# A change to a kernel

A Trainium2 kernel in raw Bass. Each change is traced through the code before it is run; then its result is given, and at the end why.

## The inputs

From the reference program:

~~~python
D_MODEL = 1024
BATCH = 1
SEQ = 512
DEPTH = 2
N_A_LAYERS = DEPTH // 2
N_B_LAYERS = DEPTH - N_A_LAYERS
LRU_WIDTH = D_MODEL * 3 // 2
LRU_BLOCKS = 16
LRU_BLOCK_W = LRU_WIDTH // LRU_BLOCKS
CONV_WIDTH = 4
LRU_C = 8.0
N_Q_HEADS = 16
N_KV_HEADS = 2
GROUP = N_Q_HEADS // N_KV_HEADS
HEAD_DIM = 64
ATT_WIDTH = N_Q_HEADS * HEAD_DIM
WINDOW = 128
BLOCK = 128
EPS = 1e-6
DEPTH_2 = 1
GRID_W = 64
A_HEADS = D_MODEL // (2 * HEAD_DIM)
A_KV_HEADS = A_HEADS // 4
A_WINDOW = 128
A_BLOCK = 128
B_HEADS = D_MODEL // (2 * HEAD_DIM)
B_KH_MAX = 8
B_KW = 16
D_FF = 4 * D_MODEL
A_WIDTH = A_HEADS * HEAD_DIM
A_KV_WIDTH = A_KV_HEADS * HEAD_DIM
B_WIDTH = B_HEADS * HEAD_DIM
IN_WIDTH = A_WIDTH + 2 * A_KV_WIDTH + 3 * B_WIDTH + 2 * D_MODEL
_drawn_inputs = setup_inputs
def setup_inputs(seed=0):
    out = dict(first_inputs(seed))
    for name, value in second_inputs(seed + 1).items():
        if name != "x":
            out[name + "_2"] = value
    return out
def setup_inputs(seed=0):
    import zlib
    import numpy as np
    out = dict(_drawn_inputs(seed))
    spreads = {}
    factors = {'a_norm_g': 5.0,
     'a_gate_r_b': 8.0,
     'a_gate_i_b': 8.0,
     'kv_norm_g': 8.0,
     'k_norm_g': 8.0,
     'b_norm_g': 8.0,
     'q_norm_g': 8.0,
     'sinks': 27.527,
     'norm_mix_2': 8.0,
     'b_gate_2': 200.0,
     'sink_2': 8.0,
     'rpb_2': 43.338,
     'norm_mlp_2': 25.368,
     'norm_final_2': 22.863}
    for name, (base, spread) in spreads.items():
        noise = np.random.default_rng([zlib.crc32(name.encode()), seed]).standard_normal(out[name].shape)
        drawn = base * np.exp(spread * noise) if base else spread * noise
        out[name] = __import__('jax').numpy.asarray(drawn.astype(out[name].dtype))
    for name, factor in factors.items():
        out[name] = (out[name] * factor).astype(out[name].dtype)
    return out
~~~

## The kernel

This version passes the check below. Parts that the changes do not touch are left out, as marked.

~~~python
import concourse.bass as bass
from concourse import mybir
from contextlib import ExitStack
import numpy as np
F = mybir.dt.float32
R = mybir.dt.float32r
ACT = mybir.ActivationFunctionType
ALU = mybir.AluOpType
S = 512
D = 1024
KD = 8
# ... lines 12 to 20 stand in the diff
PAR_N = 0
for _n, _w in [("a_g", 8), ("kv_g", 8), ("b_g", 8), ("mix_g", 8), ("mlp_g", 8), ("fin_g", 8), ("cw", 48), ("cb", 12),
               ("br", 12), ("bi", 12), ("lam", 12), ("bg", 16), ("gq", 1), ("gk", 1), ("sinks", 16), ("sink2", 8)]:
    PAR[_n] = (PAR_N, PAR_N + _w)
    PAR_N += _w
CST = {}
CST_N = 0
for _n, _w in [("ident", 128), ("ones", 128), ("perm", 128), ("D1", 256), ("D2", 384),
               ("qs1", 8), ("qs2", 4), ("eps", 1), ("hind", 2)]:
    CST[_n] = (CST_N, CST_N + _w)
    CST_N += _w
SL1 = [2.0 ** (-0.5 * (h + 1)) for h in range(16)]
SL2 = [2.0 ** (-1.0 * (h + 1)) for h in range(8)]
HBR, HBI, P4, N4, HBG, NSK, NSK2, GQ8, TMP = 0, 12, 24, 36, 48, 64, 80, 88, 96
class Stream:
    def __init__(self, e):
        self.e, self.had = e, {}
    def wait_ge(self, sem, value):
        if self.had.get(id(sem), 0) < value:
            self.had[id(sem)] = value
            self.e.wait_ge(sem, value)
def merge(lanes):
    heads = []
    for n, lane in enumerate(lanes):
        tick = next(lane, None)
        if tick is not None:
            heads.append((tick, n, lane))
    while heads:
# ... lines 49 to 53 left out
class Chunks:
    def __init__(self):
        self.tiles, self.of, self.bank, self.frees, self.evicted, self.before = [], [], {}, {}, {}, {}
        self.end, self.ring, self.at, self.n_dve, self.n_act, self.user = {}, 7, 0, 0, 0, {}
    def take(self, name):
        b = self.at % self.ring
        self.at = b + 1
        self.bank[name], self.before[name], self.user[b] = b, self.user.get(b), name
# ... lines 62 to 122 left out
        ch.one(("z", c), KD)
    for j in range(KD):
        ch.one(("z", 18 + j), KD)
        ch.one(("pa", j), 4)
    ch.one(("z", 26), KD)
    ch.one(("z", 27), KD)
    ch.ring = 7
    for j in range(KD):
        ch.one(("pb", j), 4)
        if j < 6:
            ch.one(("z", 28 + j), KD)
    ch.seq([("wc", j) for j in range(KD)], KD, 4, 7)
    for hf in range(2):
        ch.seq([("up", hf, c) for c in range(16)], KD, 2, 7)
        ch.seq([("dn", hf, j) for j in range(KD)], 16, 4, 13)
    return ch
def build(nc, xT, wst, par, cst, sel, nbias, out):
    ctx = ExitStack()
    with ctx:
        def sem(n):
            return ctx.enter_context(nc.semaphore(n))
        def sb(n, shape, dt=F, c=ctx):
            return c.enter_context(nc.sbuf_tensor(n, shape, dt))
        def f32(ap):
            return ap.bitcast(F)
        ch = gemm_plan()
        n_tiles = len(ch.tiles)
        assert n_tiles == wst.shape[0] * UT, (n_tiles, wst.shape)
# ... lines 151 to 158 stand in the diff
        sq = [sb(f"sq{i}", [128, S])[:, :] for i in range(2)]
        ssq = sb("ssq", [128, S])[:, :]
        drv = sb("drv", [128, 160])
        stat = sb("stat", [128, 4, 8])
        rs4 = sb("rs4", [128, 5])
        xgh = sb("xgh", [128, KD, S], R)
        xgl = sb("xgl", [128, KD, S], R)
        bank = [ctx.enter_context(nc.psum_tensor(f"ps{i}", [128, 512], F))[:, :] for i in range(8)]
        SB, TB, PV, NB = (3, 4), (5, 6), 7, 7
        ph = ExitStack()
        xsh_t = sb("xsh", [128, 4, S], R, ph)
        xsl_t = sb("xsl", [128, 4, S], R, ph)
        ub = [sb(f"ub{i}", [128, S + 4], F, ph) for i in range(2)]
        xs = [sb(f"xs{i}", [128, S], F, ph)[:, :] for i in range(5)]
        sg = [sb(f"sg{i}", [128, S], F, ph)[:, :] for i in range(3)]
        aa = [sb(f"aa{i}", [128, S], F, ph)[:, :] for i in range(3)]
        cc = [sb(f"cc{i}", [128, S], F, ph)[:, :] for i in range(3)]
        gu_a, th_a, trr = (sb(n, [128, S], F, ph)[:, :] for n in ("gu", "th", "trr"))
        tii = [sb(f"tii{i}", [128, S], F, ph)[:, :] for i in range(2)]
        qq = [sb(f"qq{i}", [128, S], F, ph)[:, :] for i in range(2)]
        yh_t = sb("yh", [128, 12, S], R, ph)
        yl_t = sb("yl", [128, 12, S], R, ph)
        ph.close()
        ph = ExitStack()
        y2h = sb("y2h", [128, KD, S], R, ph)
        y2l = sb("y2l", [128, KD, S], R, ph)
        selt = sb("selt", [128, 640], F, ph)
        q1 = sb("q1", [128, KD, S], F, ph)
# ... lines 187 to 198 left out
        yah = sb("yah", [128, 4, S], R, ph)
        yal = sb("yal", [128, 4, S], R, ph)
        ybh = sb("ybh", [128, 4, S], R, ph)
        ybl = sb("ybl", [128, 4, S], R, ph)
        gu_c = [sb("gu3", [128, S], F, ph)[:, :], sq[1]]
        th_c = [sb(f"th3{i}", [128, S], F, ph)[:, :] for i in range(2)]
        qa = sb("qa", [128, 4, S], F, ma)
        kea = sb("kea", [128, 4, S], F, ma)
        Va = sb("Va", [128, NBLK, 128], F, ma)
        ma.close()
        mg = sb("mg", [128, KD, S], F, ph)
        sb("va_pad", [128, 512], F, ph)
        bst = [sb(f"bst{i}", [128, 2, 256], F, qk) for i in range(2)]
        Pt2 = [sb(f"Pt2{i}", [128, 384], F, qk)[:, :] for i in range(8)]
        PT2 = [sb(f"PT2{i}", [128, S], F, qk)[:, :] for i in range(3)]
        rstd8 = sb("rstd8", [128, S], F, qk)[:, :]
        qb = sb("qb", [128, 4, S], F, qk)
        kb_t = sb("kb", [128, 8, S], F, qk)
        Vb = sb("Vb", [128, NBLK, S], F, qk)
        qk.close()
        mh = sb("mh", [128, KD, S], R, ph)
        ml = sb("ml", [128, KD, S], R, ph)
        ph.close()
        ph = ExitStack()
        fh = sb("fh", [128, 16, S], R, ph)
        fl = sb("fl", [128, 16, S], R, ph)
        rl = [sb(f"rl{i}", [128, S], F, ph)[:, :] for i in range(2)]
        f2 = [sb(f"f2{i}", [128, S], F, ph)[:, :] for i in range(2)]
        ot = sb("ot", [128, KD, S], F, ph)
        NP = 2
        xf = sb("xf", [128, NP, S], F, ph)
        ph.close()
        raw_in = [sem(f"raw_in{i}") for i in range(NRAW)]
        x_in = [sem(f"x_in{i}") for i in range(5)]
        par_in, cst_in, sel_in = (sem(n) for n in ("par_in", "cst_in", "sel_in"))
        bias_in = [sem(f"bias_in{i}") for i in range(2)]
        out_done = sem("out_done")
        tile_done, nsum_done, nb_done = sem("tile_done"), sem("nsum_done"), sem("nb_done")
        hsum_done, hturn_done, spread_done, perm_done = (sem(n) for n in ("hsum_done", "hturn_done", "spread_done", "perm_done"))
        vturn_done, score_done, turn_done, prod_done = (sem(n) for n in ("vturn_done", "score_done", "turn_done", "prod_done"))
        hi_done, xh_done, kvh_done, sq_done, rt_done, rstd_done = (
            sem(n) for n in ("hi_done", "xh_done", "kvh_done", "sq_done", "rt_done", "rstd_done"))
        exp_lam, ci_done, xsh_done, th_done, gate_read, a_done, t_done, q2_done, c_done, yh_done = (
            sem(n) for n in ("exp_lam", "ci_done", "xsh_done", "th_done", "gate_read", "a_done", "t_done", "q2_done",
                             "c_done", "yh_done"))
        hrt_done, qr_done, v_done, exp_done, es1_done, pta_done, o_done = (
            sem(n) for n in ("hrt_done", "qr_done", "v_done", "exp_done", "es1_done", "pta_done", "o_done"))
        rstd8_done, y2h_done, gt_done, mh_done, fsq_done, fh_done, xf_done = (
            sem(n) for n in ("rstd8_done", "y2h_done", "gt_done", "mh_done", "fsq_done", "fh_done", "xf_done"))
        lo_done, xl_done, kvl_done, odd_done, rcp_done, diag_done, drv_done, ev_done = (
            sem(n) for n in ("lo_done", "xl_done", "kvl_done", "odd_done", "rcp_done", "diag_done", "drv_done", "ev_done"))
        conv_done = [sem(f"conv_done{i}") for i in range(2)]
        xsl_done, silu_done, ix_done, c2_done, scan_done, y_done = (
            sem(n) for n in ("xsl_done", "silu_done", "ix_done", "c2_done", "scan_done", "y_done"))
        hrcp_done, qn_done, ke_done, bias_done, es0_done, es2_done, rd_done, ptd_done = (
            sem(n) for n in ("hrcp_done", "qn_done", "ke_done", "bias_done", "es0_done", "es2_done", "rd_done", "ptd_done"))
        silu2_done, y2_done, y2l_done, ka_done, kb_done, qb_done, ol_done, mb_done, ml_done, fl_done, fin_done = (
            sem(n) for n in ("silu2_done", "y2_done", "y2l_done", "ka_done", "kb_done", "qb_done", "ol_done", "mb_done",
                             "ml_done", "fl_done", "fin_done"))
        u0_done, sum_done, b_done, yl_done, zero_done, nrm_done, fin2_done = (
            sem(n) for n in ("u0_done", "sum_done", "b_done", "yl_done", "zero_done", "nrm_done", "fin2_done"))
        def P_(n, i=None, j=None):
# ... lines 261 to 272 left out
        def blk(n):
            return slice(n * 128, n * 128 + 128)
        A_X = end["silu", 11] + 1
        A_END = end["wa", 7] + 1
        B_X = end["bq", 15] + 1
        B_END = end["wb", 7] + 1
        C_X = end["z", 33] + 1
        C_END = end["wc", 7] + 1
        STARTS = [0, A_END, B_END, C_END]
        DRV_ALL = 8
        ev_at, last = {}, 0.0
        for name in sorted(end, key=lambda n: end[n]):
            if name[0] not in ("gr", "gi"):
                last = max(end[name] + 1.2, last + 0.7, 20.0 if name[0] in ("conv", "silu") else 0.0)
                if name[0] == "conv" and name[1] > 1:
                    last = max(last, ev_at["conv", name[1] - 2] + 4.1)
                if name[0] == "silu" and name[1]:
                    last = max(last, ev_at["silu", name[1] - 1] + 2.2)
                ev_at[name] = last
        def ev_no(name):
            return ch.frees[name][1]
        V_NO = {("v1",): 1, ("va",): 2, ("vt", 0): 3, ("vt", 1): 4, ("vt", 2): 5, ("vt", 3): 6}
        def wait_bank(q, name):
            p = ch.before[name]
            if p is None:
                return
            if p[0] == "vt":
                q.wait_ge(v_done, V_NO[p])
            elif p[0] in ("gr", "gi"):
# ... lines 302 to 309 stand in the diff
            for n in range(NBLK):
                k0 = max(0, n - 1)
                for p in range(2):
                    jobs.append(dict(kind="s", g=g, n=n, p=p, k0=k0, nk=n + 1 - k0))
        for n in range(NBLK):
            k0, k1 = max(0, n - 1), min(NBLK, n + 2)
            for p in range(2):
                jobs.append(dict(kind="w", n=n, p=p, k0=k0, nk=k1 - k0))
        for h in range(8):
            jobs.append(dict(kind="n", h=h, p=h % 2, k0=0, nk=2))
        for m, job in enumerate(jobs):
            first = {"s": 0, "w": 16, "n": 24}[job["kind"]]
            job["no"], job["first"], job["t0"] = m, first, t_no
            t_no += job["nk"]
        SETS = {"s": (0, 16, 406.0, 0.655), "w": (16, 24, 602.0, 1.22), "n": (24, 32, 697.0, 1.6)}
        def plan_steps(kind):
            a, z, tick, step = SETS[kind]
            todo = []
            for n in range(a, z + (2 if kind == "s" else 1)):
                sc = [("score", n, i) for i in range(4)] if n < z else []
                tu = [("turn", n - 1, kb) for kb in range(jobs[n - 1]["nk"])] if n > a and n - 1 < z else []
                pr = [("prod", n - 1, kb) for kb in range(jobs[n - 1]["nk"])] if n > a and n - 1 < z else []
                if kind == "s":
                    pr = [("prod", n - 2, kb) for kb in range(jobs[n - 2]["nk"])] if n - 2 >= a else []
                    for s in (pr[0:1], sc[0:2], pr[1:2], tu[0:1], sc[2:4], tu[1:2]):
                        todo.extend(s)
                    continue
                early = pr[0:1] if len(tu) > 3 else []
# ... lines 338 to 361 left out
        def grid_inner(ap):
            return ap.rearrange("p (r c) -> p r c", r=8)[:, :, 8:56].rearrange("p r (b c) -> p b r c", b=3)
        def grid_keys(ap):
            return ap.rearrange("p (r b c) -> p b r c", r=8, b=4)
        def key_block(i, kb):
            return (i + kb) if i < 3 else 3 * kb
        def keys(job):
            return slice(job["k0"] * 128, (job["k0"] + job["nk"]) * 128)
        NORM_AT = [13.5, 347.5, 555.5, 955.5, 4000.0]
        HEAD_CHUNKS = [("kv", 0), ("bq", 0), ("bq", 1), ("bq", 2), ("bq", 3), ("bq", 4), ("bq", 5), ("bq", 6), ("bq", 7)]
        HEAD_U = [qu[0]] + [q1[:, c, :] for c in range(8)]
        def head_tick(i):
            return ev_at[HEAD_CHUNKS[i]]
        HEADS = [(HEAD_U[0:5], bank[PV], 10, head_tick(4) + 5.0), (HEAD_U[5:9], bank[2], 8, head_tick(8) + 5.0)]
        SUMS = {1: "wa", 2: "wb", 3: "wc"}
        def gate_tick(c):
            return end["gi", c] + 1.2
        def root_tick(g):
            return gate_tick(3 * g + 2) + 5.0
        def scan_tick(c):
            g, m = c // 3, c % 3
            return root_tick(g) + 3.5 + (6.0 if g < 3 else 3.5) * m
        def y_tick(c):
            done = [step_at["prod", m, jobs[m]["nk"] - 1] for m in (7, 15)]
            return max(ev_at["bq", 8 + c] + 2.4, done[c // 4] + 1.4 + 1.1 * (c % 4))
        block = ctx.enter_context(nc.Block())
        @block.sync
        def _(e):
# ... lines 390 to 399 stand in the diff
                e.dma_start(part[:, :], par).then_inc(par_in, 16)
                yield -59.5
                for i, (k0, k1) in enumerate(((1, 2), (2, 4), (4, 6), (6, 8))):
                    e.dma_start(xt[:, k0:k1, :], xT[:, k0:k1, :]).then_inc(x_in[i + 1], 16)
                yield -58.5
                e.dma_start(cstt[:, :], cst).then_inc(cst_in, 16)
                yield end["wa", 0]
                q.wait_ge(yl_done, 12)
                e.dma_start(selt[:, :], sel).then_inc(sel_in, 16)
            def biases():
                for h in range(8):
                    yield end["z", 7] if h < 2 else step_at["score", 24 + h - 2, 3] + 1.0
                    if h >= 2:
                        q.wait_ge(bias_done, 4 * (24 + h - 2) + 4)
                    q.wait_ge(tile_done, B_END)
                    e.dma_start(bst[h % 2][:, :, :], nbias[h]).then_inc(bias_in[h % 2], 16)
            def stores():
                yield 5000
                for n, j in enumerate(range(NP, KD)):
                    q.wait_ge(fin_done, n + 1)
                    e.dma_start(out[:, j, :], ot[:, j, :]).then_inc(out_done, 16)
                q.wait_ge(out_done, 16 * KD)
            merge([weights(), starts(), biases(), stores()])
        @block.tensor
        def _(e):
            q = Stream(e)
            def x_ready(s, k):
                q.wait_ge(xh_done, 8 * s + k + 1)
# ... lines 428 to 444 left out
                    q.wait_ge(kvh_done, k + 1)
                    q.wait_ge(kvl_done, k + 1)
                    return y2h[:, k, :], y2l[:, k, :]
                if kind == "bq":
                    return x_ready(1, k)
                if kind == "wb":
                    q.wait_ge(y2h_done, k + 1)
                    q.wait_ge(y2l_done, k + 1)
                    return y2h[:, k, :], y2l[:, k, :]
                if kind == "z":
                    return x_ready(2, k)
                if kind == "pa":
                    q.wait_ge(o_done, 8 + 4)
                    q.wait_ge(ol_done, 4)
                    return yah[:, k, :], yal[:, k, :]
                if kind == "pb":
                    q.wait_ge(o_done, 8 + 4 + k + 1)
                    q.wait_ge(ol_done, 4 + k + 1)
                    return ybh[:, k, :], ybl[:, k, :]
                if kind == "wc":
                    q.wait_ge(mh_done, k + 1)
                    q.wait_ge(ml_done, k + 1)
                    return mh[:, k, :], ml[:, k, :]
                if kind == "up":
                    return x_ready(3, k)
                q.wait_ge(fh_done, 16 * name[1] + k + 1)
                q.wait_ge(fl_done, 16 * name[1] + k + 1)
                return fh[:, k, :], fl[:, k, :]
# ... lines 473 to 492 stand in the diff
            def norm(s, tick):
                yield tick
                parts = [ssq]
                q.wait_ge(cst_in, 16)
                if s == 0:
                    q.wait_ge(sum_done, 4)
                    q.wait_ge(odd_done, 4)
                    parts = [ssq, rstd]
                elif s == 4:
                    q.wait_ge(sum_done, 35)
                    q.wait_ge(sq_done, 49)
                    parts = [ssq, sq[48 % 2]]
                else:
                    q.wait_ge(sum_done, 4 + 8 * s)
                q.wait_ge(rstd_done, s)
                if s == 2:
                    q.wait_ge(o_done, 8)
                if s == 3:
                    q.wait_ge(ol_done, 8)
                for n in range(NBLK):
                    for i, src in enumerate(parts):
                        done = e.matmul(bank[NB][:, n:n + 1], src[:, blk(n)], C_("ones")[:, 0:1], start=(i == 0),
                                        stop=(i == len(parts) - 1))
                done.then_inc(nsum_done, 1)
                yield tick + 5
                q.wait_ge(diag_done, s + 1)
                q.wait_ge(rt_done, s + 1)
                e.matmul(bank[NB], C_("ones"), ssq, start=True, stop=True).then_inc(nb_done, 1)
# ... lines 521 to 523 left out
            def head_sums():
                for i in range(9):
# ... lines 526 to 532 left out
                    for n in range(NBLK):
                        done = e.matmul(hb[:, 16 * n + 2 * j:16 * n + 2 * j + 2], sq[i % 2][:, blk(n)],
                                        cstt[:, a:a + 2], start=True, stop=True)
                    done.then_inc(hsum_done, 1)
            def head_spread(part_):
# ... lines 538 to 540 left out
                for n in range(NBLK):
                    done = e.transpose(hb[0:m, blk(n)], hs[:, n, 0:m], ident)
                done.then_inc(hturn_done, 1)
                q.wait_ge(sel_in, 16)
                for i in range(len(us)):
# ... lines 546 to 549 left out
                    e.matmul(hb, selt[:, blk(i)], qr, start=True, stop=True).then_inc(spread_done, 1)
# ... lines 551 to 558 left out
            def turn_v(name, src, tick, o):
# ... lines 560 to 563 left out
                for n in range(NBLK):
                    done = e.transpose(o[:, blk(n)], src[:, blk(n)], ident)
                done.then_inc(vturn_done, 1)
            def scores(kind):
                for m in range(*SETS[kind][:2]):
                    job = jobs[m]
                    for i in range(4):
# ... lines 571 to 574 left out
                        if kind == "s":
# ... lines 576 to 580 left out
                            e.matmul(o[:, 0:w], q1[:, 4 * g + i, blk(n)], ke[g][p][:, keys(job)], start=True,
                                     stop=True).then_inc(score_done, 1)
                        elif kind == "w":
# ... lines 584 to 588 left out
                            e.matmul(o[:, 0:w], qa[:, i, blk(n)], kea[:, 2 * (i // 2) + p, keys(job)], start=True,
                                     stop=True).then_inc(score_done, 1)
                        else:
# ... lines 592 to 601 left out
                            e.matmul(o[:, 0:256], qb[:, c, blk(i)], seen, start=True, stop=True).then_inc(score_done, 1)
            def turns(kind):
                for m in range(*SETS[kind][:2]):
                    job = jobs[m]
                    for kb in range(job["nk"]):
# ... lines 607 to 610 left out
                        for i in range(4):
                            q.wait_ge(nrm_done, 4 * m + i + 1)
                            done = e.transpose(bank[TB[t % 2]][:, blk(i)], p_tile(m, i)[0][:, blk(kb)], ident)
                        done.then_inc(turn_done, 1)
            def prods(kind):
                for m in range(*SETS[kind][:2]):
# ... lines 617 to 619 left out
                    for kb in range(job["nk"]):
# ... lines 621 to 629 left out
                        q.wait_ge(v_done, {"s": 1, "w": 2, "n": 6}[kind])
                        src = t_tile(m, kb)[0]
                        first, final = kb == 0, kb == job["nk"] - 1
                        if kind == "s":
                            g = job["g"]
                            done = e.matmul(bank[PV][r, :], V1[:, job["k0"] + kb, 64 * g:64 * g + 64], src, start=first, stop=final)
                        elif kind == "w":
                            for g in range(2):
                                done = e.matmul(bank[PV][r, 256 * g:256 * g + 256], Va[:, job["k0"] + kb, 64 * g:64 * g + 64],
                                                src[:, 256 * g:256 * g + 256], start=first and g == 0, stop=final and g == 1)
                        else:
                            h = job["h"]
                            for i in range(4):
                                done = e.matmul(grid_block(bank[PV][r, :], i), Vb[:, key_block(i, kb), 64 * h:64 * h + 64],
                                                src[:, blk(i)], start=first and i == 0, stop=final and i == 3)
                        done.then_inc(prod_done, 1)
            lanes = [gemm(), head_sums(), head_spread(0), head_spread(1), perm_ka(),
                     turn_v(("kv", 1), qu[1], ev_at["kv", 1] + 2.3, bank[TB[1]]),
                     turn_v(("z", 5), th_c[0], ev_at["z", 5] + 2.1, bank[TB[1]])]
            lanes += [norm(s, NORM_AT[s]) for s in range(5)]
            lanes += [turn_v(("z", 14 + c), th_c[c % 2], ev_at["z", 14 + c] + 2.0, bank[ch.bank["vt", c]]) for c in range(4)]
            for kind in SETS:
                lanes += [scores(kind), turns(kind), prods(kind)]
            merge(lanes)
        @block.scalar
        def _(e):
            q = Stream(e)
            def load_x0():
# ... lines 658 to 669 stand in the diff
                    q.wait_ge(par_in, 16)
                    q.wait_ge(x_in[x_part[k]], 16)
                    e.activation(xgh[:, k, :], xt[:, k, :], ACT.Copy, scale=P_("a_g", k)).then_inc(xh_done, 1)
            def first_squares():
                for k in range(KD):
                    yield 1.0 + 1.3 * k
                    if k % 2 == 0:
                        q.wait_ge(sum_done, k // 2)
                    else:
                        q.wait_ge(odd_done, k // 2)
                    e.activation(sq[k % 2], xt[:, k, :], ACT.Square).then_inc(sq_done, 1)
            def exp_lambda():
                yield 4.5
                q.wait_ge(drv_done, 8)
                e_ = drvc(TMP + 12, TMP + 24)
                e.activation(e_, e_, ACT.Exp).then_inc(exp_lam, 1)
            def norm(s):
                yield NORM_AT[s] + 0.6
                q.wait_ge(nsum_done, s + 1)
                q.wait_ge(diag_done, s)
                e.activation(rs4[:, 0:4], bank[NB][:, 0:4], ACT.Sqrt, bias=C_("eps", 0)).then_inc(rt_done, 1)
                yield NORM_AT[s] + 6.0
                q.wait_ge(nb_done, s + 1 + (s == 4))
                if s == 0:
                    q.wait_ge(nsum_done, 1)
                else:
                    q.wait_ge(ev_done, ev_no([("silu", 11), ("bq", 15), ("z", 33), ("up", 1, 15)][s - 1]))
                e.activation(rstd, bank[0] if s == 4 else bank[NB], ACT.Copy).then_inc(rstd_done, 1)
            def conv(c):
# ... lines 699 to 705 left out
                if c >= 4:
                    q.wait_ge(tile_done, end["gi", 3 * ((c - 4) // 3) + 2] + 1)
                e.activation(xsh_t[:, c % 4, :], xs[c % 5], ACT.Copy).then_inc(xsh_done, 1)
# ... lines 709 to 713 left out
            def gate(c):
                yield gate_tick(c)
                q.wait_ge(drv_done, 24)
                q.wait_ge(tile_done, end["gr", c] + 1)
# ... lines 718 to 720 left out
                q.wait_ge(tile_done, end["gi", c] + 1)
# ... lines 722 to 739 left out
            def scan(c):
                yield scan_tick(c) + 2.0
                q.wait_ge(y_done, c + 1)
                e.activation(yh_t[:, c, :], sg[c % 3], ACT.Copy).then_inc(yh_done, 1)
            def splits(s, j):
# ... lines 745 to 748 left out
                if s == 1:
                    q.wait_ge(yl_done, 12)
                    e.activation(y2h[:, j, :], xt[:, j, :], ACT.Copy, scale=P_("kv_g", j)).then_inc(kvh_done, 1)
                q.wait_ge(tile_done, (0, A_X, B_X, C_X)[s])
                e.activation(xgh[:, j, :], xt[:, j, :], ACT.Copy, scale=P_(("", "b_g", "mix_g", "mlp_g")[s], j)).then_inc(xh_done, 1)
# ... lines 754 to 774 left out
            def head_roots(part_):
# ... lines 776 to 785 left out
                e.activation(qr[0:m, :], hb[0:m, :], ACT.Copy).then_inc(qr_done, 1)
            def copy_v(n, dst, src, tick):
                yield tick
                q.wait_ge(vturn_done, n)
                q.wait_ge(tile_done, A_END if n == 1 else B_END)
                e.activation(dst, src.rearrange("p (n c) -> p n c", n=NBLK), ACT.Copy).then_inc(v_done, 1)
# ... lines 792 to 796 left out
            def y_high(c):
                yield y_tick(c) + 1.0
                q.wait_ge(y2_done, c + 1)
                q.wait_ge(tile_done, end["kv", 1] + 1)
                e.activation(y2h[:, c, :], sgt[:, c, :], ACT.Copy).then_inc(y2h_done, 1)
# ... lines 802 to 818 left out
            def turn_copies(kind):
                for m in range(*SETS[kind][:2]):
                    for kb in range(jobs[m]["nk"]):
                        t = jobs[m]["t0"] + kb
                        if t % 2:
# ... lines 824 to 827 left out
                            e.activation(o, bank[TB[t % 2]], ACT.Copy).then_inc(pta_done, 1)
            def outs():
                for m in range(1, 32, 2):
# ... lines 831 to 834 left out
                    if job["kind"] == "s":
                        g, n = job["g"], job["n"]
                        e.activation(q1[:, 4 * g:4 * g + 4, blk(n)], src, ACT.Copy).then_inc(o_done, 1)
                    elif job["kind"] == "w":
                        e.activation(yah[:, :, blk(job["n"])], src, ACT.Copy).then_inc(o_done, 1)
                    else:
                        e.activation(ybh[:, job["h"] // 2, :], bank[PV], ACT.Copy).then_inc(o_done, 1)
            def eighth():
                yield NORM_AT[2] + 8.0
                q.wait_ge(rstd_done, 3)
                q.wait_ge(tile_done, B_END)
                e.activation(rstd8, rstd, ACT.Copy, scale=0.125).then_inc(rstd8_done, 1)
# ... lines 847 to 855 left out
            def merged_high():
                for j in range(KD):
# ... lines 858 to 860 left out
                    e.activation(mh[:, j, :], mg[:, j, :], ACT.Copy, scale=0.5).then_inc(mh_done, 1)
            def ups(hf, c):
# ... lines 863 to 868 left out
                q.wait_ge(tile_done, C_END)
                e.activation(f2[c % 2], rl[c % 2], ACT.Square).then_inc(fsq_done, 1)
                q.wait_ge(fsq_done, n + 1)
                if hf:
                    q.wait_ge(tile_done, end["dn", 0, 7] + 1)
                e.activation(fh[:, c, :], f2[c % 2], ACT.Copy).then_inc(fh_done, 1)
            def last_squares():
                for j in range(KD):
                    yield ev_at["dn", 1, j] + 0.5
                    q.wait_ge(ev_done, ev_no(("dn", 1, j)))
                    q.wait_ge(sum_done, 27 + j if j < 2 else 28 + j - 1)
                    e.activation(sq[(41 + j) % 2], xt[:, j, :], ACT.Square).then_inc(sq_done, 1)
                    if j == 5:
                        e.activation(rs4[:, 4:5], C_("eps", 0), ACT.Sqrt)
                    if j < NP:
                        e.activation(xf[:, j, :], xt[:, j, :], ACT.Copy, scale=P_("fin_g", j)).then_inc(xf_done, 1)
            def stores():
                yield 5000
                for j in range(NP):
                    q.wait_ge(fin2_done, j + 1)
                    e.dma_start(out[:, j, :], ot[:, j, :]).then_inc(out_done, 16)
            lanes = [load_x0(), weights_high(), first_high(), first_squares(), exp_lambda(), head_squares(), head_roots(0),
                     head_roots(1), outs(), eighth(), gates_c(), merged_high(), last_squares(), stores()]
            lanes += [norm(s) for s in range(5)]
            lanes += [lane(c) for c in range(12) for lane in (conv, silu, gate, scan)] + [roots(g) for g in range(4)]
            lanes += [splits(s, j) for s in (1, 2, 3) for j in range(KD)]
            lanes += [copy_v(1, V1[:, :, :], bank[TB[1]], ev_at["kv", 1] + 3.5), copy_v(2, Va[:, :, :], bank[TB[1]], ev_at["z", 5] + 3.2)]
            lanes += [copy_v(3 + c, Vb[:, :, blk(c)], bank[ch.bank["vt", c]], ev_at["z", 14 + c] + 3.0) for c in range(4)]
            lanes += [silu_b(c) for c in range(8)] + [y_high(c) for c in range(8)]
            lanes += [lane(kind) for kind in SETS for lane in (exps, turn_copies)]
            lanes += [ups(hf, c) for hf in range(2) for c in range(16)]
            merge(lanes)
        @block.vector
# ... lines 902 to 913 stand in the diff
                    yield -18.5 + k
                    q.wait_ge(xh_done, k + 1)
                    e.scalar_tensor_tensor(xgl[:, k, :], xt[:, k, :], P_("a_g", k), f32(xgh[:, k, :]), ALU.mult,
                                           ALU.subtract).then_inc(xl_done, 1)
            def first_sums():
                for k in range(1, KD, 2):
                    yield 2.0 + 1.3 * k
                    q.wait_ge(sq_done, k + 1)
                    if k == 1:
                        e.tensor_copy(rstd, sq[1]).then_inc(odd_done, 1)
                    else:
                        q.wait_ge(odd_done, k // 2)
                        e.tensor_tensor(rstd, rstd, sq[1], ALU.add).then_inc(odd_done, 1)
            def derive():
                yield 0.5
                q.wait_ge(par_in, 16)
                q.wait_ge(cst_in, 16)
                for o, src in ((HBR, "br"), (HBI, "bi"), (HBG, "bg")):
                    w = PAR[src][1] - PAR[src][0]
                    e.tensor_scalar(drvc(o, o + w), P_(src), 0.5, None, ALU.mult, ALU.bypass).then_inc(drv_done, 1)
                for o, src in ((NSK, "sinks"), (NSK2, "sink2")):
                    w = PAR[src][1] - PAR[src][0]
                    e.tensor_scalar(drvc(o, o + w), P_(src), -1.0, None, ALU.mult, ALU.bypass).then_inc(drv_done, 1)
                e.tensor_scalar(drvc(GQ8, GQ8 + 8), C_("qs1"), P_("gq"), None, ALU.mult, ALU.bypass).then_inc(drv_done, 1)
                nl, e_, z_, z2, s_ = (drvc(TMP + 12 * i, TMP + 12 * i + 12) for i in range(5))
                yield 2.5
                e.tensor_scalar(nl, P_("lam"), -1.0, None, ALU.mult, ALU.bypass).then_inc(drv_done, 1)
# ... lines 941 to 979 left out
            def scaled(name, o, stage):
                q.wait_ge(tile_done, end[name] + 1)
                q.wait_ge(rstd_done, stage + 1)
                e.tensor_tensor(o, bank[ch.bank[name]], rstd, ALU.mult).then_inc(ev_done, 1)
            def conv(c):
# ... lines 985 to 998 left out
                if c >= 4:
                    q.wait_ge(tile_done, end["gi", 3 * ((c - 4) // 3) + 2] + 1)
                e.tensor_tensor(xsl_t[:, c % 4, :], x_, f32(xsh_t[:, c % 4, :]), ALU.subtract).then_inc(xsl_done, 1)
# ... lines 1002 to 1028 left out
            def add_x(name):
                j = name[-1]
                q.wait_ge(tile_done, end[name] + 1)
                e.tensor_tensor(xt[:, j, :], bank[ch.bank[name]], xt[:, j, :], ALU.add).then_inc(ev_done, 1)
            def residual(s, j):
# ... lines 1034 to 1039 left out
                if s == 1:
                    q.wait_ge(kvh_done, j + 1)
                    e.scalar_tensor_tensor(y2l[:, j, :], xt[:, j, :], P_("kv_g", j), f32(y2h[:, j, :]), ALU.mult,
                                           ALU.subtract).then_inc(kvl_done, 1)
                q.wait_ge(xh_done, 8 * s + j + 1)
                e.scalar_tensor_tensor(xgl[:, j, :], xt[:, j, :], P_(g, j), f32(xgh[:, j, :]), ALU.mult,
                                       ALU.subtract).then_inc(xl_done, 1)
            def heads():
                for i in range(9):
                    name = HEAD_CHUNKS[i]
                    yield ev_at[name]
                    q.wait_ge(tile_done, A_END)
# ... lines 1052 to 1084 left out
            def y_mix(c):
# ... lines 1086 to 1092 left out
                q.wait_ge(tile_done, end["kv", 1] + 1)
                e.tensor_tensor(y2l[:, c, :], sgt[:, c, :], f32(y2h[:, c, :]), ALU.subtract).then_inc(y2l_done, 1)
            def biases(kind):
                for m in range(*SETS[kind][:2]):
                    job = jobs[m]
                    w = 128 * job["nk"]
                    for i in range(4):
# ... lines 1100 to 1128 left out
                        if i % 2:
                            pair = 2 * m + i // 2
                            rd = stat_(m, 3, i - 1, i + 1)
                            if kind == "n":
# ... lines 1133 to 1136 left out
                                continue
# ... lines 1138 to 1162 left out
            def key_a():
                yield ev_at["z", 4]
                q.wait_ge(tile_done, B_END)
# ... lines 1166 to 1178 left out
            def query_a():
                for c in range(4):
                    name = ("z", c)
                    yield ev_at[name]
                    q.wait_ge(tile_done, end[name] + 1)
                    e.scalar_tensor_tensor(qa[:, c, :], bank[ch.bank[name]], C_("qs2", c), rstd, ALU.mult, ALU.mult).then_inc(ev_done, 1)
            def key_b(c):
                name = ("z", 10 + c)
                yield ev_at[name]
                q.wait_ge(tile_done, end[name] + 1)
# ... lines 1189 to 1195 left out
            def value_b(c):
# ... lines 1197 to 1199 left out
                q.wait_ge(tile_done, end[name] + 1)
                e.tensor_tensor(th_c[c % 2].rearrange("p (b r c) -> p b r c", b=4, r=8), grid_keys(bank[ch.bank[name]]),
                                grid_keys(rstd), ALU.mult).then_inc(ev_done, 1)
            def query_b(c):
                name = ("z", 6 + c)
                yield ev_at[name]
                q.wait_ge(tile_done, end[name] + 1)
# ... lines 1207 to 1212 left out
            def out_lows():
                for m in range(17, 32, 2):
# ... lines 1215 to 1217 left out
                    if job["kind"] == "w":
                        src = bank[PV].rearrange("p (c t) -> p c t", c=4)
                        e.tensor_tensor(yal[:, :, blk(job["n"])], src, f32(yah[:, :, blk(job["n"])]), ALU.subtract).then_inc(ol_done, 1)
                    else:
                        c = job["h"] // 2
                        e.tensor_tensor(ybl[:, c, :], bank[PV], f32(ybh[:, c, :]), ALU.subtract).then_inc(ol_done, 1)
# ... lines 1224 to 1235 left out
            def merge_a():
                for j in range(KD):
                    name = ("pa", j)
                    yield ev_at[name]
                    q.wait_ge(tile_done, end[name] + 1)
# ... lines 1241 to 1243 left out
            def merge_b():
                for j in range(KD):
                    name = ("pb", j)
                    yield ev_at[name]
                    q.wait_ge(tile_done, end[name] + 1)
# ... lines 1249 to 1253 left out
            def merged_low():
                for j in range(KD):
                    yield ev_at["pb", j] + 2.8
                    q.wait_ge(mh_done, j + 1)
                    e.scalar_tensor_tensor(ml[:, j, :], mg[:, j, :], 0.5, f32(mh[:, j, :]), ALU.mult, ALU.subtract).then_inc(ml_done, 1)
            def ups(hf, c):
# ... lines 1260 to 1262 left out
                q.wait_ge(tile_done, max(end[name] + 1, C_END))
# ... lines 1264 to 1268 left out
                if hf:
                    q.wait_ge(tile_done, end["dn", 0, 7] + 1)
                e.tensor_tensor(fl[:, c, :], f2[c % 2], f32(fh[:, c, :]), ALU.subtract).then_inc(fl_done, 1)
# ... lines 1272 to 1293 left out
        def _(e):
            q = Stream(e)
            def zeros():
# ... lines 1297 to 1300 left out
                q.wait_ge(tile_done, A_END)
# ... lines 1302 to 1309 left out
                q.wait_ge(tile_done, B_END)
# ... lines 1311 to 1345 left out
            def y_low(c):
# ... lines 1347 to 1349 left out
                e.tensor_tensor(yl_t[:, c, :], sg[c % 3], f32(yh_t[:, c, :]), ALU.subtract).then_inc(yl_done, 1)
# ... lines 1351 to 1389 left out
def weight_stream(a):
# ... lines 1391 to 1441 left out
    return np.ascontiguousarray(s.reshape(-1, UT, 128, 128).transpose(0, 2, 1, 3).reshape(-1, 128, UT * 128))
# ... lines 1443 to 1459 left out
    put("bg", cols(a["b_gate_2"][0]))
    put("gq", np.concatenate([a["q_norm_g"][0]] * 2)[:, None])
    put("gk", np.concatenate([a["k_norm_g"]] * 2)[:, None])
    put("sinks", a["sinks"][0][None, :])
    put("sink2", a["sink_2"][0][None, :])
    return p
def neighbour_bias(rpb):
    r, c = np.arange(128) // 16, np.arange(128) % 16
    e_r, e_c = np.arange(128) // 16, np.where(c < 8, c, 48 + c)
    key = np.arange(256)
    kr, kc, kb = key % 128 // 16, key % 16, key // 128
    full = np.full((8, 128, 2, 256), -BIG, np.float32)
    for n, (qr, qc, ck) in enumerate(((r, 8 + c, 16 * kb + kc), (e_r, e_c, 48 * kb + kc))):
        dr, dc = kr[None, :] - qr[:, None] + 7, ck[None, :] - qc[:, None] + 15
        first = np.clip(qc - 8, 0, 48)[:, None]
        seen = (ck[None, :] >= first) & (ck[None, :] < first + 16)
        full[:, :, n, :] = np.where(seen[None], rpb[:, dr, np.clip(dc, 0, 30)], full[:, :, n, :])
    return full
def kernel(**inputs):
    import concourse.bacc as bacc
    from concourse.bass_utils import run_bass_kernel_spmd as run
    a = {k: np.asarray(v) for k, v in inputs.items()}
    i = np.arange(128)
    arrays = {
        "xT": np.ascontiguousarray(a["x"][0].T.reshape(KD, 128, S).transpose(1, 0, 2)),
        "wst": weight_stream(a),
        "par": params(a),
        "cst": constants(),
# ... lines 1488 to 1494 stand in the diff
    r = run(nc, [arrays], core_ids=[0])
    y = np.asarray(r.results[0]["outT"])
    return np.ascontiguousarray(y.transpose(1, 0, 2).reshape(D, S).T)[None]
~~~

## The check

Each version is built for the chip and then run in the instruction-level simulator with its race detector on. The run must end, and the outputs must be finite and agree with the reference within bounds. A version can fail by a data race, a semaphore race, a deadlock, NaN or inf, wrong values, a read of memory that it has not written, or a refusal by the build. The simulator fills memory that was never written with NaN and refuses most reads of bytes that still belong to an earlier tile. The race detector takes semaphore waits and drains, with what follows from them, as order. Queue order serves between TensorE's matmuls and transposes, except in the row-tile case below; on another engine it does not order a compute instruction's write after an earlier compute instruction's read, whatever the distance. It also counts as data races, when nothing orders them, two engines on one PSUM bank and 32-partition quadrant, reads included; two matmuls from different row tiles of one tiling mode into one bank and quadrant; and two Pool instructions in which different Q7 cores both read or both write the same 16 partitions, the cores being counted from each operand's start partition. A wait on an engine's compute instruction covers its earlier compute instructions. Most reads of SBUF or PSUM bytes last written under another tensor's name are refused, padding included.

## Change 1, to the kernel above

~~~diff
--- before.py
+++ after.py
@@ -12,9 +12,8 @@
 LW = 1536
 NBLK = 4
 UT = 8
-HT = 4
 NRAW = 3
-NHL = 5
+NHL = 4
 BIG = 1.0e30
 GATE_TILES = [(0, 0), (1, 0), (0, 1), (1, 1), (2, 1), (1, 2), (2, 2)]
 PAR = {}
@@ -151,8 +150,8 @@
         end = ch.end
         xt = sb("xt", [128, KD, S])
         raw_t = sb("raw", [128, NRAW, UT * 128])
-        wh_t = sb("wh", [128, NHL, HT * 128], R)
-        wl_t = sb("wl", [128, NHL, HT * 128], R)
+        wh_t = sb("wh", [128, NHL, UT * 128], R)
+        wl_t = sb("wl", [128, NHL, UT * 128], R)
         part = sb("part", [128, PAR_N])
         cstt = sb("cstt", [128, CST_N])
         rstd = sb("rstd", [128, S])[:, :]
@@ -302,8 +301,11 @@
                 q.wait_ge(gate_read, ch.frees[p][1])
             else:
                 q.wait_ge(ev_done, ev_no(p))
-        def half_free(q, h):
-            q.wait_ge(tile_done, HT * (h - NHL) + HT)
+        def unit_free(q, u):
+            q.wait_ge(tile_done, UT * (u - NHL) + UT)
+        def raw_there(q, u, half=1):
+            n = u // NRAW
+            q.wait_ge(raw_in[u % NRAW], 16 * (half + 1) if u == 0 else 16 * (n + 1) + (16 if u % NRAW == 0 else 0))
         D1, D2 = C_("D1"), C_("D2")
         jobs, t_no = [], 0
         for g in range(2):
@@ -390,10 +392,14 @@
             q = Stream(e)
             def weights():
                 for u in range(wst.shape[0]):
-                    yield -60 + u if u < NRAW else 8.0 * u - 33.0
+                    yield -60 + u if u < NRAW else 8.0 * u - 40.0
                     if u >= NRAW:
-                        q.wait_ge(hi_done, 2 * (u - NRAW) + 2)
-                        q.wait_ge(lo_done, 2 * (u - NRAW) + 2)
+                        q.wait_ge(hi_done, u - NRAW + 2)
+                        q.wait_ge(lo_done, u - NRAW + 2)
+                    if u == 0:
+                        for i in range(2):
+                            e.dma_start(raw_t[:, 0, 512 * i:512 * i + 512], wst[0, :, 512 * i:512 * i + 512]).then_inc(raw_in[0], 16)
+                        continue
                     e.dma_start(raw_t[:, u % NRAW, :], wst[u, :, :]).then_inc(raw_in[u % NRAW], 16)
             def starts():
                 yield -70
@@ -473,20 +479,20 @@
             def gemm():
                 for t, (name, k, stop) in enumerate(ch.tiles):
                     yield float(t)
-                    h, s = t // HT, t % HT
+                    u, s = t // UT, t % UT
                     if k == 0:
                         wait_bank(q, name)
                         if name[0] == "wb" and ch.bank[name] == 2:
                             q.wait_ge(qn_done, 9)
                         if name[0] == "pb" and ch.bank[name] > 2:
                             q.wait_ge(ol_done, 8)
-                    if s == 0:
-                        q.wait_ge(hi_done, h + 1)
-                        q.wait_ge(lo_done, h + 1)
+                    if s == 0 or t == 4:
+                        q.wait_ge(hi_done, 1 if t == 0 else u + 2)
+                        q.wait_ge(lo_done, 1 if t == 0 else u + 2)
                     a, b = moving(name, k)
                     o = bank[ch.bank[name]]
-                    high = wh_t[:, h % NHL, blk(s)]
-                    low = wl_t[:, h % NHL, blk(s)]
+                    high = wh_t[:, u % NHL, blk(s)]
+                    low = wl_t[:, u % NHL, blk(s)]
                     e.matmul(o, high, a, start=(k == 0), stop=False)
                     e.matmul(o, high, b, start=False, stop=False)
                     e.matmul(o, low, a, start=False, stop=stop).then_inc(tile_done, 1)
@@ -658,12 +664,15 @@
                 yield -70
                 e.dma_start(xt[:, 0:1, :], xT[:, 0:1, :]).then_inc(x_in[0], 16)
             def weights_high():
-                for h in range(n_tiles // HT):
-                    yield {0: -20.0, 1: -16.5}.get(h, 4.0 * h - 14.0)
-                    u, i = h // 2, h % NHL
-                    q.wait_ge(raw_in[u % NRAW], 16 * (u // NRAW + 1))
-                    half_free(q, h)
-                    e.activation(wh_t[:, i, :], raw_t[:, u % NRAW, h % 2 * 512:h % 2 * 512 + 512], ACT.Copy).then_inc(hi_done, 1)
+                for i in range(2):
+                    yield (-20.0, -16.5)[i]
+                    raw_there(q, 0, i)
+                    e.activation(wh_t[:, 0, 512 * i:512 * i + 512], raw_t[:, 0, 512 * i:512 * i + 512], ACT.Copy).then_inc(hi_done, 1)
+                for u in range(1, n_tiles // UT):
+                    yield {1: -6.0}.get(u, 8.0 * u - 20.0)
+                    raw_there(q, u)
+                    unit_free(q, u)
+                    e.activation(wh_t[:, u % NHL, :], raw_t[:, u % NRAW, :], ACT.Copy).then_inc(hi_done, 1)
             def first_high():
                 for k in range(KD):
                     yield -19.0 + k
@@ -902,12 +911,16 @@
         def _(e):
             q = Stream(e)
             def weights_low():
-                for h in range(n_tiles // HT):
-                    yield {0: -19.5, 1: -16.2}.get(h, 4.0 * h - 13.0)
-                    u, i = h // 2, h % NHL
-                    q.wait_ge(hi_done, h + 1)
-                    half_free(q, h)
-                    e.tensor_tensor(wl_t[:, i, :], raw_t[:, u % NRAW, h % 2 * 512:h % 2 * 512 + 512], f32(wh_t[:, i, :]),
+                for i in range(2):
+                    yield (-19.5, -16.2)[i]
+                    q.wait_ge(hi_done, i + 1)
+                    e.tensor_tensor(wl_t[:, 0, 512 * i:512 * i + 512], raw_t[:, 0, 512 * i:512 * i + 512],
+                                    f32(wh_t[:, 0, 512 * i:512 * i + 512]), ALU.subtract).then_inc(lo_done, 1)
+                for u in range(1, n_tiles // UT):
+                    yield {1: -5.0}.get(u, 8.0 * u - 18.0)
+                    q.wait_ge(hi_done, u + 2)
+                    unit_free(q, u)
+                    e.tensor_tensor(wl_t[:, u % NHL, :], raw_t[:, u % NRAW, :], f32(wh_t[:, u % NHL, :]),
                                     ALU.subtract).then_inc(lo_done, 1)
             def first_low():
                 for k in range(KD):
@@ -1488,7 +1501,7 @@
         "sel": np.concatenate([i[:, None] == 2 * c + i[None, :] // 64 for c in range(5)], axis=1).astype(np.float32),
         "nbias": neighbour_bias(a["rpb_2"][0]),
     }
-    nc = bacc.Bacc("TRN2", target_bir_lowering=False, num_devices=1)
+    nc = bacc.Bacc("TRN2", target_bir_lowering=False, num_devices=1, dynamic_dma_scratch_size=1024)
     aps = [nc.dram_tensor(n, v.shape, F, kind="ExternalInput").ap() for n, v in arrays.items()]
     o = nc.dram_tensor("outT", (128, KD, S), F, kind="ExternalOutput").ap()
     build(nc, *aps, o)
~~~

### Trace

1. The hunks, in order.
 - Constants: `HT` is dropped and `NHL` goes from 5 to 4.
 - `wh_t` and `wl_t` change from [128, 5, 512] to [128, 4, 1024].
 - `half_free` becomes `unit_free`, and `raw_there` is added with waits on `raw_in`.
 - Sync `weights()`: new ticks, new `hi_done`/`lo_done` thresholds, and unit 0 split into two DMAs that both increment `raw_in[0]`.
 - Tensor `gemm`: slots by unit, and waits at `s == 0 or t == 4`.
 - Scalar `weights_high` and vector `weights_low`: two halves of unit 0, then whole units.
 - `bacc.Bacc`: `dynamic_dma_scratch_size=1024`.

2. Space. Does the growth fit? Each weight buffer was 5·512·4 = 10240 bytes per partition and is now 4·1024·4 = 16384. Two buffers grow by 12288 bytes. The Trainium skill's SBUF page sets the DMA-descriptor scratch at 16 KiB per partition. If the new argument counts bytes per partition, it releases 16384 − 1024 = 15360 bytes, more than the growth. The printed DMAs come from sync and scalar, and the scratch serves DMAs issued from the Pool queue. The full total cannot be formed from the printed lines; the difference is in favour of fitting.

3. Counting `hi_done` and `lo_done`. Unit 0 gives two increments, later units one each, so unit u is complete at u + 2.
 - `gemm` at t=0 waits for 1, at t=4 (u=0) for 2, at t=8 (u=1) for 3, and at the last unit U for U+2. Tiles 0 to 3 read columns 0 to 511, which the first half writes; tiles 4 to 7 read the second half.
 - Vector unit 1 waits `hi_done` 3, and its halves wait 1 and 2.
 These agree.

4. Slot reuse in `wh_t`/`wl_t`. Unit 4 goes to slot 0. `unit_free` asks `tile_done` ≥ 8·(4−4)+8 = 8, and unit 0 owns tiles 0 to 7. Unit 5 asks 16. Units 1 to 3 produce values of 0 or below, which `Stream.wait_ge` skips, and those slots are fresh. The vector read of `wh_t` is covered too: the matmuls of that unit first waited on `lo_done`. No early overwrite occurs.

5. Raw slot reuse. The DMA for u=3 rewrites raw slot 0 and waits `hi_done` ≥ 3−3+2 = 2 and `lo_done` ≥ 2, which means both halves of unit 0 have been read. u=4 waits 3, unit 1 complete; u=10 waits 9, unit 7 complete. The rewrite follows the reads.

6. Could the coarser ring lock up? Scalar reaches unit u at tick 8u−20 and may wait for tile 8(u−3), at tick 8u−24, already earlier in merged order. The vector half follows at 8u−18, and the tensor engine needs the unit at 8u. Sync issues it at 8u−40, after unit u−3's work at 8u−44 (scalar) and 8u−42 (vector). At the start, sync u=3 stands at −16; its second scalar half stands at −16.5 and its vector half at −16.2. All the waits point backwards, at least in the printed lanes. The selection load blocks sync at `end["wa", 0]` for `yl_done` 12, but the weight lead there is longer than before (40 against 33). No cycle shows.

7. Now the values of `raw_in`. Slot 0 receives 32 from unit 0, then 16 from each of units 3, 6 and so on. `raw_there(q, 3)` has n=1 and waits 16·2+16 = 48; unit 6 waits 64. Units 1 and 2 wait 16; unit 4 waits 32. The totals are right. Between units on one slot, the next DMA waits for `hi_done`, and that instruction had waited for the full previous total, so those increments are not mixed.

8. Unit 0 alone differs. Sync executes `for i in range(2): e.dma_start(raw_t[:, 0, 512 * i:512 * i + 512], ...).then_inc(raw_in[0], 16)` with no wait in between. Scalar then executes `raw_there(q, 0, 0)`, which is `raw_in[0]` ≥ 16, and reads columns 0 to 511. Does 16 mean that the first DMA has landed?
 Each transfer spans 128 partitions, so it runs on 16 DMA engines and each engine posts +1 after its own share. The Trainium skill's DMA page states that completion is not first-in first-out per issuing engine, and that two DMAs in flight on one semaphore can let a wait pass before the earlier one has fully landed. For example, twelve increments from the first half and four from the second already make 16, with four engines' shares of columns 0 to 511 still missing.
 Two different sets of increments can therefore meet the wait. Nothing ahead of the activation supplies another order: its tick −20 only places it in the scalar stream, and `unit_free` is absent for this half. The second wait, 32, is sound because it needs every increment of both.

9. Is there something that closes it elsewhere? The old code sent unit 0 as one DMA and both halves waited for 16, a single source. The pieces of `xt` each have their own `x_in[i]`, and the bias tiles alternate between two semaphores with `bias_done` waits. `out_done` is shared but waited only at its full total, 16·KD. Only the new pair on `raw_in[0]` has an intermediate threshold with both transfers in flight.

10. Operand legality: the 1024-column activation and `tensor_tensor` read and write SBUF only, in fp32 and float32r as before, with both vector inputs starting at partition 0. No PSUM bank is added. `wh_t` half 0 is written by scalar before the vector reads it, through `hi_done` 1.

11. Weighing. Counts, slots, order of the lanes and space are consistent. The one fault is the wait `raw_in[0]` ≥ 16 in front of the first weight activation: it can be met by increments of either half's DMA, and it exists on every schedule at the very start of the run. It would be reported as a semaphore race first; the possible stale read of raw columns is its consequence. The remaining doubt is whether the detector counts two transfers of one queue as ordered, which the DMA page contradicts.

Verdict before the run: it fails with a semaphore race (chance of passing: 17 in 100).

### Result

The version failed with a semaphore race.

~~~text
SemaphoreRace: Activation (I-6825) waits for semaphore $100 raw_in0 >= 16, which can be met by SP (I-53) (incremented it to 16) and also by SP (I-54) (incremented it to 32): on hardware the wait may pass after either.
~~~

## Trying a fix

Step 8 found this fault. The Activation wait `raw_in0 >= 16` is `raw_there(q, 0, 0)`, and SP's I-53 and I-54 are the two half DMAs of unit 0. A repair must give each half its own semaphore, which keeps both transfers in flight.

~~~diff
--- before.py
+++ after.py
@@ -229,4 +229,5 @@
         ph.close()
         raw_in = [sem(f"raw_in{i}") for i in range(NRAW)]
+        raw_first = sem("raw_first")
         x_in = [sem(f"x_in{i}") for i in range(5)]
         par_in, cst_in, sel_in = (sem(n) for n in ("par_in", "cst_in", "sel_in"))
@@ -305,6 +306,8 @@
             q.wait_ge(tile_done, UT * (u - NHL) + UT)
         def raw_there(q, u, half=1):
-            n = u // NRAW
-            q.wait_ge(raw_in[u % NRAW], 16 * (half + 1) if u == 0 else 16 * (n + 1) + (16 if u % NRAW == 0 else 0))
+            if u == 0 and half == 0:
+                q.wait_ge(raw_first, 16)
+            else:
+                q.wait_ge(raw_in[u % NRAW], 16 * (u // NRAW + 1))
         D1, D2 = C_("D1"), C_("D2")
         jobs, t_no = [], 0
@@ -399,5 +402,5 @@
                     if u == 0:
                         for i in range(2):
-                            e.dma_start(raw_t[:, 0, 512 * i:512 * i + 512], wst[0, :, 512 * i:512 * i + 512]).then_inc(raw_in[0], 16)
+                            e.dma_start(raw_t[:, 0, 512 * i:512 * i + 512], wst[0, :, 512 * i:512 * i + 512]).then_inc((raw_first, raw_in[0])[i], 16)
                         continue
                     e.dma_start(raw_t[:, u % NRAW, :], wst[u, :, :]).then_inc(raw_in[u % NRAW], 16)
~~~

Only the first half raises `raw_first`, and only the second brings `raw_in[0]` to 16. Unit 3 adds its 16 after `hi_done` 2, so its reader waits for 32, with one transfer outstanding on the semaphore. The patch costs one more semaphore. The remaining risk is a later fault in the coarser ring, in an order against left-out lines, that the first message hid; the printed counts speak against it. Chance of passing: 85 in 100.

The patched version passed the check.

The pass confirms that each half of unit 0 now answers to its own semaphore and that the patched version's space and counts hold; the patched version was not run on a chip. The patch cures the fault: both transfers stay in flight, each wait for unit 0 has a single source, and the larger units and shorter rings remain. It gives up one semaphore and no overlap, and the printed lines show no other place to mend. A second semaphore was not the only possible repair, as "must" in the try has it: a wait for 32 before either half is read would also have removed the race with both transfers in flight, but the first half's activation would then have waited for both.

## Why change 1 failed

On a semaphore that only DMAs raise, an increment that a wait for at least a count does not count is safe only when it is ordered after the wait, or after the increments that the wait counted. The second half's increments were ordered after neither.

A run on a chip could go wrong: the DMA page reports stale reads on trn2 when two DMAs in flight share a semaphore, and in the failing version columns 0 to 511 of the raw tile could be read before they land. That harm was not run for this kernel.

The trace in hindsight. The trace's verdict before the run was right. Step 8 decided it: two transfers in flight on `raw_in[0]` and an intermediate wait of 16. Step 9 rightly separated `out_done`, which is waited only at its full total.

Step 6 is false in "All the waits point backwards". Sync's u=4 stands at 8·4 − 40 = −8 and waits for `hi_done` and `lo_done` at 3, which unit 1 gives at the ticks −6 and −5 set by `{1: -6.0}` and `{1: -5.0}`, so unit u−3's work is not earlier there. No cycle follows, since unit 1's own load is issued at −59. The tile that brings `tile_done` to 8(u−3) also stands at tick 8u−25, not 8u−24, which changes nothing.

The result settles the doubt in step 11: the detector did not take the increments of these two transfers of one queue as ordered. The patched version, with the same buffers and scratch argument, shows that the space of step 2, whose argument's unit was a guess, fits.

To carry over. For each wait for at least a count, check that every increment it does not count is ordered after the wait, or after the increments that it counts. Splitting one load into several DMAs on one semaphore, so that work can start on the first piece, can break this; issue order on one queue does not give that order.
